# A change to a kernel

A Trainium2 kernel in raw Bass. Each change is traced through the code before it is run; then its result is given, and at the end why.

## The inputs

From the reference program:

~~~python
D_MODEL = 1024
BATCH = 1
SEQ = 256
DEPTH = 1
DEC_BATCH = 1
DEC_SEQ = 64
PAST_LEN = 512
CHUNK = 64
N_META = 16
N_HEADS = 8
N_KV = 2
Q_PER_KV = N_HEADS // N_KV
HEAD_DIM = 64
D_ATTN = N_HEADS * HEAD_DIM
D_KV = N_KV * HEAD_DIM
WINDOW = 128
WIN_CHUNKS = WINDOW // CHUNK
ROPE_DIM = HEAD_DIM // 4
ROPE_THETA = 500000.0
D_RNN = D_MODEL
N_RNN_BLOCKS = 8
RNN_BLOCK = D_RNN // N_RNN_BLOCKS
CONV_W = 4
LRU_C = 8.0
N_GROUPS = 4
EXPERTS_PER_GROUP = 4
N_EXPERTS = N_GROUPS * EXPERTS_PER_GROUP
TOP_K_INNER = 2
D_EXPERT = 512
ALPHA = (2 * DEPTH) ** 0.25
BETA = (8 * DEPTH) ** -0.25
LN_EPS = 1e-5
D_IN = D_ATTN + 2 * D_KV + 2 * D_RNN + 2 * D_MODEL
IN_SPLITS = (D_ATTN, D_ATTN + D_KV, D_ATTN + 2 * D_KV, D_ATTN + 2 * D_KV + D_RNN, D_ATTN + 2 * D_KV + 2 * D_RNN)
kernel_name = 'hybrid_swa_sink_rglru_hmoe_stream_step'
~~~

The reference program's inputs, by name, type and shape:

~~~text
x_prompt: float32 [1, 256, 1024]
x_sample: float32 [1, 64, 1024]
cache_meta_k: float32 [1, 1, 16, 2, 64]
cache_meta_v: float32 [1, 1, 16, 2, 64]
cache_win_k: float32 [1, 1, 128, 2, 64]
cache_win_v: float32 [1, 1, 128, 2, 64]
state_conv: float32 [1, 1, 3, 1024]
state_h: float32 [1, 1, 1024]
meta_tokens: float32 [16, 1024]
ln_in_g: float32 [1024]
ln_in_b: float32 [1024]
w_in: float32 [1, 1024, 4864]
b_gate: float32 [1, 2048]
attn_sinks: float32 [1, 8]
conv_w: float32 [1, 4, 1024]
conv_b: float32 [1, 1024]
w_rg_a: float32 [1, 8, 128, 128]
b_rg_a: float32 [1, 1024]
w_rg_x: float32 [1, 8, 128, 128]
b_rg_x: float32 [1, 1024]
lru_lambda: float32 [1, 1024]
w_branch_attn: float32 [1, 512, 1024]
w_branch_rnn: float32 [1, 1024, 1024]
w_out: float32 [1, 1024, 1024]
ln1_g: float32 [1, 1024]
ln1_b: float32 [1, 1024]
w_group: float32 [1, 1024, 4]
b_group: float32 [1, 4]
w_router: float32 [1, 1024, 4, 4]
b_router: float32 [1, 4, 4]
w_gate: float32 [1, 16, 1024, 512]
w_up: float32 [1, 16, 1024, 512]
w_down: float32 [1, 16, 512, 1024]
ln2_g: float32 [1, 1024]
ln2_b: float32 [1, 1024]
~~~

## The kernel

This version passes the check below. Parts that the changes do not touch are left out, as marked.

~~~python
from contextlib import ExitStack
import numpy as np
import concourse.bass as bass
from concourse import mybir
F32 = mybir.dt.float32
I32 = mybir.dt.int32
ALU = mybir.AluOpType
ACT = mybir.ActivationFunctionType
AX_X = mybir.AxisListType.X
P = 128
D = 1024
KD = D // P
SEQ, DEC, META = 256, 64, 16
NTOK = SEQ + DEC
# ... lines 15 to 18 left out
ROT = HD // 4
HALF = ROT // 2
# ... lines 21 to 23 left out
CONVW = 4
# ... lines 25 to 28 left out
NE = NG * EPG
# ... lines 30 to 32 left out
OUT_ROWS = (128, 128, DEC)
TP = META + SEQ
GAP = CONVW - 1
TW = TP + GAP + DEC
# ... lines 37 to 45 left out
RING = 6
# ... lines 47 to 51 left out
def const_layout():
    cols, at = {}, 0
# ... lines 54 to 95 left out
class Ring:
# ... lines 97 to 105 left out
    def claim(self, eng, name):
        _, free, n = self.sems(name)
# ... lines 108 to 110 left out
    def arrived(self, eng, name):
        full, _, n = self.sems(name)
        eng.wait_ge(full, n + 1)
        return self.bank(name)
    def emptied(self, eng, name):
        _, free, n = self.sems(name)
        eng.wait_ge(free, n + 1)
    def f_full(self, name):
        return self.sems(name)[0]
    def f_free(self, name):
        return self.sems(name)[1]
class Steps:
    def __init__(self, eng, sem):
        self.eng, self.sem, self.n = eng, sem, 0
# ... lines 125 to 128 left out
    def settle(self):
        self.eng.wait_ge(self.sem, self.n)
# ... lines 131 to 133 left out
CHUNKS = 5
# ... lines 135 to 138 left out
def chunk_blocks(c):
    if c == 4:
        return [(0, P), (P, DEC + META)]
    lo, hi, off = chunk_keys(c)
    out, at, end = [], 0, off + hi - lo
    while at < end:
        out.append((at, min(P, end - at)))
        at += P
    return out + [(end, META)]
def pe_fills():
# ... lines 149 to 157 left out
    gr = iter(range(KD))
    for c in range(CHUNKS + 1):
        if c < CHUNKS:
# ... lines 161 to 163 left out
        for _ in range(GR_AFTER[c]):
            m.append(("gr", next(gr)))
    for mm in range(KD):
        m += [("ga", mm), ("gr_gate", mm), ("pa", mm), ("pr", mm)]
    s.append("tail")
    for kind, j in OUT_ORDER:
        s += [(kind, j, h) for h in range(2)]
# ... lines 171 to 177 stand in the diff
        def sb(name, shape, dt=F32):
            return ctx.enter_context(nc.sbuf_tensor(name, shape, dt))
        def sem(name):
            return ctx.enter_context(nc.semaphore(name))
        EXP = KD * FE + KD * FE + KF * D
        slots = sb("expert_slots", [P, 3 * EXP])
        NWORK = 3 * D + KD * (NALL + META) + 2 * KD * NTOK + 4 * NTOK + 160
# ... lines 185 to 190 left out
        class Area:
            def __init__(self, tensor, base, end):
                self.t, self.at, self.end = tensor, base, end
            def take(self, *dims):
                n = int(np.prod(dims))
                ap = self.t[:, self.at:self.at + n]
                self.at += n
                assert self.at <= self.end, (self.at, self.end)
                if len(dims) == 2:
                    ap = ap.rearrange("p (a b) -> p a b", b=dims[1])
                if len(dims) == 3:
                    ap = ap.rearrange("p (a b c) -> p a b c", b=dims[1], c=dims[2])
                return ap
        def cst(name):
            return const[:, CC[name][0]:CC[name][1]]
        ident, before, ones = cst("ident"), cst("before"), cst("ones")
        scr = Area(slots, 0, 2 * EXP)
        qkv = scr.take(3, QKV)
        qT = scr.take(CHUNKS, 4 * CHUNK)
        kT = scr.take(NALL)
        kTs = scr.take(WIN + DEC + META)
        vM, vS, vW = scr.take(P), scr.take(P), scr.take(P)
        kW, kS = scr.take(P), scr.take(P)
        prob = [scr.take(4, 272), scr.take(4, 272)]
        pT = scr.take(3, 512)
        xpad = scr.take(KD, XPAD)
        xc = scr.take(KD, TW)
# ... lines 218 to 226 stand in the diff
                for i in range(3)]
        w_down = [slots[:, i * EXP + 2 * KD * FE:(i + 1) * EXP].rearrange("p (k f) -> p k f", f=D)
                  for i in range(3)]
        area = Area(work, 0, NWORK)
        rows = area.take(3, D)
        zT = area.take(KD, NALL + META)
        rnnT = area.take(KD, NTOK)
        attnT = area.take(4, NTOK)
        merged = area.take(KD, NTOK)
        z1T = rnnT
        ea = Area(work, 3 * D, NWORK)
        xg = [ea.take(D) for _ in range(3)]
        xT = [ea.take(KD, CAP) for _ in range(3)]
        yo = [ea.take(512) for _ in range(3)]
        th_a, hid_a, hT_a = ea.take(256), ea.take(256), ea.take(256)
        th_b, hid_b, hT_b, yo_b = ea.take(P), ea.take(P), ea.take(P), ea.take(256)
        gb = sb("norm_rows", [P, 2, D])
        mtmp = [[gb[:, i, NTOK * w:NTOK * w + NTOK] for w in range(2)] for i in range(2)]
        fin = Area(slots, 0, 3 * EXP)
        yg = [[fin.take(D) for _ in range(2)] for _ in range(3)]
# ... lines 247 to 253 left out
        mv = sm.take(3, 2)
        rstd = sm.take(3)
# ... lines 256 to 258 left out
        sp_t = [sm.take(KD) for _ in range(6)]
        mx, m_c, nm, es, rs, dn, rd = [sm.take(2, 4) for _ in range(7)]
# ... lines 261 to 267 left out
        weight = [sm.take(3) for _ in range(2)]
        exi, exo = rt.take(15), rt.take(15)
        g_top, tie_top, slot_f = rt.take(3), rt.take(3), rt.take(3)
        top, item_of, rank_of = ([rt.take(3) for _ in range(2)] for _ in range(3))
        g_hot, e_sel = rt.take(3, 4), rt.take(3, 4)
        hot = [rt.take(3, 4) for _ in range(2)]
        cross = rt.take(3, 4, 4)
        e_hot = [rt.take(3, NE) for _ in range(2)]
        e_sum2, rank, level, where = (rt.take(3, NE) for _ in range(4))
        count_e, ov, ov_end, base = (rt.take(NE) for _ in range(4))
        ov_cmp, ov_exp = rt.take(NOV, NE), rt.take(NOV)
        eps = cst("eps")
        def vc(name, i, n=1):
            return vcol[:, VEC[name][0] + i:VEC[name][0] + i + n]
        banks = [ctx.enter_context(nc.psum_tensor(f"bank{i}", [P, 512], F32)) for i in range(8)]
        names_m, names_s = pe_fills()
        M = Ring(banks[0:4], [sem(f"m_full{i}") for i in range(4)], [sem(f"m_free{i}") for i in range(4)], names_m)
        S = Ring(banks[4:8], [sem(f"s_full{i}") for i in range(4)], [sem(f"s_free{i}") for i in range(4)], names_s)
        TB, HB, TH, YB, BB = banks[0:2], banks[2:5], banks[5], banks[6], banks[7]
        z1_dram = nc.dram_tensor("z1_rows", [NTOK, D], F32, kind="Internal")
# ... lines 288 to 291 left out
        norm_in = sem("norm_in")
# ... lines 293 to 299 left out
        var_ready = sem("var_ready")
        std_ready = sem("std_ready")
        rows_ready = sem("rows_ready")
        scaled = sem("scaled")
# ... lines 304 to 315 stand in the diff
        kv_out = sem("kv_out")
        tail_out = sem("tail_out")
        z1_out = sem("z1_out")
        lg_exp_in, lg_exp = sem("lg_exp_in"), sem("lg_exp")
# ... lines 320 to 330 left out
        ha_full, ha_tanh, ha_half, ha_made = [sem(f"ha_{n}") for n in ("full", "tanh", "half", "made")]
# ... lines 332 to 334 left out
        hb_full, hb_tanh, hb_half, hb_made = [sem(f"hb_{n}") for n in ("full", "tanh", "half", "made")]
        htb_full, htb_made = sem("htb_full"), sem("htb_made")
        yb_full, yb_made, yb_out = sem("yb_full"), sem("yb_made"), sem("yb_out")
        y_written = sem("y_written")
        yg_in = [sem(f"yg_in{j}") for j in range(3)]
        out_done = sem("out_done")
        def word(eng, at, most):
            return eng.value_load(ctrl_i[0:1, at:at + 1] if isinstance(at, int) else ctrl_i[0:1, bass.ds(at, 1)],
# ... lines 343 to 367 left out
        def _(sp):
# ... lines 369 to 371 left out
            sp.dma_start(rows[:, 0, :], xp[0:P, :]).then_inc(x_in[0], 16)
            sp.dma_start(const[:], t["const"]).then_inc(const_in, 16)
            sp.dma_start(rows[:, 1, :], xp[P:2 * P, :]).then_inc(x_in[1], 16)
            sp.dma_start(rows[0:DEC, 2, :], xs).then_inc(x_in[2], 16)
            sp.dma_start(rows[DEC:DEC + META, 2, :], t["meta_tokens"]).then_inc(x_in[2], 16)
            def unit(u):
                if u >= RING:
                    unit_consumed(sp, u - RING)
                dst, done = ring[u % RING], unit_in[u % RING]
                wide = dst.rearrange("p (k n) -> p k n", n=256)
                if u == U_RG:
                    half = dst.rearrange("p (w n e) -> p w n e", w=2, e=P)
                    sp.dma_start(half[:, 0], t["w_rg_a"][0].rearrange("n c e -> c n e")).then_inc(done, 16)
                    sp.dma_start(half[:, 1], t["w_rg_x"][0].rearrange("n c e -> c n e")).then_inc(done, 16)
                elif u < U_MERGE:
                    col = 256 * u if u < U_RG else C_GR + 256 * (u - U_GR)
                    sp.dma_start(wide, w_in[:, :, col:col + 256]).then_inc(done, 16)
                elif u < U_OUT:
                    mp, kind = divmod(u - U_MERGE, 4)
                    cols = slice(256 * mp, 256 * mp + 256)
                    if kind < 2:
                        col = C_GL + D * kind + 256 * mp
                        sp.dma_start(wide, w_in[:, :, col:col + 256]).then_inc(done, 16)
                    elif kind == 2:
                        for g in range(NKV):
                            src = w_pa[256 * g:256 * g + 256, cols].rearrange("(c d) n -> d c n", d=HD)
                            sp.dma_start(wide[HD * g:HD * g + HD, 0:4], src).then_inc(done, 16)
                    else:
                        sp.dma_start(wide, w_pr[:, cols].rearrange("(k p) n -> p k n", p=P)).then_inc(done, 16)
                else:
                    c = 256 * (u - U_OUT)
                    sp.dma_start(wide, w_o[:, c:c + 256].rearrange("(k p) n -> p k n", p=P)).then_inc(done, 16)
            def load_hidden(e, s):
                src = (t["w_gate"][0, e:e + 1], t["w_up"][0, e:e + 1]) if isinstance(e, int) else \
                    (t["w_gate"][0, bass.ds(e, 1)], t["w_up"][0, bass.ds(e, 1)])
                sp.dma_start(w_gate[s], src[0].rearrange("o (k p) f -> p (o k) f", p=P)).then_inc(g_in[s], 16)
                sp.dma_start(w_up[s], src[1].rearrange("o (k p) f -> p (o k) f", p=P)).then_inc(u_in[s], 16)
            def load_down(e, s):
                src = t["w_down"][0, e:e + 1] if isinstance(e, int) else t["w_down"][0, bass.ds(e, 1)]
                sp.dma_start(w_down[s], src.rearrange("o (k p) f -> p (o k) f", p=P)).then_inc(d_in[s], 16)
            def expert(e, s):
                load_hidden(e, s)
                load_down(e, s)
            for u in range(U_MERGE + 8):
                unit(u)
            sp.wait_ge(rnn_made, 4)
            M.emptied(sp, ("PV", CHUNKS - 1))
            sp.wait_ge(tail_staged, 1)
            sp.wait_ge(kv_out, 16 * 6)
            expert(0, 0)
            for u in range(U_MERGE + 8, U_MERGE + 12):
                unit(u)
            expert(1, 1)
            for u in range(U_MERGE + 12, NUNIT):
                unit(u)
            for u in range(NUNIT - RING, NUNIT):
                unit_consumed(sp, u)
            expert(2, 2)
            with sp.Fori(1, NE // 3) as n:
                for s in range(3):
                    i = 3 * n + s
                    sp.wait_ge(hta_full, i - 2)
                    load_hidden(i, s)
                    sp.wait_ge(ya_full, i - 2)
                    load_down(i, s)
            sp.wait_ge(hta_full, NE - 3)
            load_hidden(NE - 1, 0)
            sp.wait_ge(ya_full, NE - 3)
            load_down(NE - 1, 0)
            sp.wait_ge(ctrl_done, 1)
            count = sp.value_load(ctrl_i[0:1, W_COUNT:W_COUNT + 1], min_val=0, max_val=NOV)
            with sp.If(count > 0):
                with sp.Fori(0, count) as v:
                    sp.wait_ge(ya_full, v + NE)
                    e = sp.value_load(ctrl_i[0:1, bass.ds(v, 1)], min_val=0, max_val=NE - 1)
                    expert(e, 1)
            for j, dst in enumerate((y_prompt[0, 0:P, :], y_prompt[0, P:SEQ, :], y_sample[0])):
                sp.wait_ge(rows_ready, 7 + j)
                sp.dma_start(dst, rows[0:OUT_ROWS[j], j, :]).then_inc(out_done, 16)
            sp.wait_ge(out_done, 48)
            sp.wait_ge(kv_out, 96)
            sp.wait_ge(tail_out, 64)
        @block.gpsimd
        def _(pool):
# ... lines 456 to 464 left out
            pool.dma_start(vrow[a:b, :], t["state_h"][0, 0].rearrange("(c p) -> c p", p=P)).then_inc(vec_in, 16)
# ... lines 466 to 471 left out
            pool.dma_start(kS[DEC:DEC + META, :], t["cache_meta_k"][0, 0].rearrange(flat)).then_inc(cache_in, 16)
            pool.dma_start(vS[DEC:DEC + META, :], t["cache_meta_v"][0, 0].rearrange(flat)).then_inc(cache_in, 16)
# ... lines 474 to 484 left out
            for j in range(3):
                n = TILE_ROWS[j]
                nc.gpsimd.tensor_scalar(rows[0:n, j, :], rows[0:n, j, :], ALPHA, None, ALU.mult).then_inc(scaled, 1)
            M.emptied(pool, ("qkv", 2, 2))
            pool.dma_start(vM[0:META, :], qkv[DEC:DEC + META, 2, QKV - P:QKV]).then_inc(vm_in, 16)
# ... lines 490 to 510 left out
            for j in range(3):
                n = OUT_ROWS[j]
                nc.gpsimd.tensor_scalar(rows[0:n, j, :], rows[0:n, j, :], ALPHA, None, ALU.mult).then_inc(rows_scaled2, 1)
# ... lines 514 to 529 left out
            for j in range(3):
                for k in range(2):
                    nc.gpsimd.indirect_dma_start(
                        out=yg[j][k][0:OUT_ROWS[j], :], out_offset=None, in_=y_dram[:, :],
                        in_offset=bass.IndirectOffsetOnAxis(ap=slot_i[0:OUT_ROWS[j], k, j:j + 1], axis=0))\
                        .then_inc(yg_in[j], 16)
        @block.tensor
        def _(pe):
# ... lines 538 to 545 left out
            for j in range(3):
                n = TILE_ROWS[j]
                pe.wait_ge(rows_ready, j + 1)
# ... lines 549 to 564 left out
            nc.tensor.transpose(b[:, 0:NVEC], vrow[0:NVEC, :], ident[0:NVEC, 0:NVEC]).then_inc(S.f_full("vec"), 1)
# ... lines 566 to 602 left out
            def scores(c):
                for g in range(4):
# ... lines 605 to 608 left out
                    if c < 4:
                        lo, hi, _ = chunk_keys(c)
# ... lines 611 to 615 left out
            def attend(c):
# ... lines 617 to 624 left out
                for i in range(len(blocks)):
                    M.emptied(pe, ("PT", c, i))
                if c == 0:
                    pe.wait_ge(vm_in, 16)
                for kv in range(NKV):
                    for half in range(2):
                        g = 2 * kv + half
                        for i, (at, n) in enumerate(blocks):
# ... lines 633 to 642 left out
            for name in (("QT", 0), ("QT", 1), ("QT", 2), "KT", "KS"):
                M.emptied(pe, name)
            gr = iter(range(KD))
            for c in range(CHUNKS + 1):
                if c < CHUNKS:
# ... lines 648 to 650 left out
                for _ in range(GR_AFTER[c]):
                    cc = next(gr)
                    chan(U_GR + cc // 2, cc, ("gr", cc), lambda k: zT[:, k, META:NALL], KD)
            for m in range(KD):
                u = U_MERGE + 4 * (m // 2)
                fills = ((0, "ga", lambda k: zT[:, k, META:NALL], KD), (1, "gr_gate", lambda k: zT[:, k, META:NALL], KD),
                         (2, "pa", lambda k: attnT[:, k, :], 4), (3, "pr", lambda k: rnnT[:, k, :], KD))
                for o, name, rhs, kk in fills:
# ... lines 659 to 665 stand in the diff
            nc.tensor.transpose(b[0:64, 0:P], stage, ident).then_inc(S.f_full("tail"), 1)
            pe.wait_ge(merge_made, KD)
            for kind, j in OUT_ORDER:
                n = OUT_ROWS[j]
                if kind == "z1T":
                    pe.wait_ge(rows_ready, 3 + j + 1)
# ... lines 672 to 685 left out
            for j in range(3):
                n = OUT_ROWS[j]
                for h in range(2):
                    S.emptied(pe, ("z1T", j, h))
# ... lines 690 to 711 left out
            def turn(i, s, n):
                pe.wait_ge(xg_in[s], 16 * (n + 1))
                wait_past(pe, xt_made, i)
                for h in range(2):
                    for k in range(4):
                        mm = nc.tensor.transpose(TB[h][:, k * CAP:k * CAP + CAP], xg[s][0:CAP, P * (4 * h + k):P * (4 * h + k) + P],
                                                 ident[0:CAP, 0:CAP])
# ... lines 719 to 724 left out
            def hidden(i, s, n):
                pe.wait_ge(xt_made, i + 1)
                pe.wait_ge(g_in[s], 16 * (n + 1))
                tiles(HB[s], slice(0, 256), lambda k: xT[s][:, k, 0:FIRST],
                      lambda k, j: w_gate[s][:, k, 256 * j:256 * j + 256], KD, FIRST)
                pe.wait_ge(u_in[s], 16 * (n + 1))
                tiles(HB[s], slice(256, 512), lambda k: xT[s][:, k, 0:FIRST],
                      lambda k, j: w_up[s][:, k, 256 * j:256 * j + 256], KD, FIRST).then_inc(ha_full, 1)
            def down(i, s, n):
                pe.wait_ge(d_in[s], 16 * (n + 1))
                pe.wait_ge(hta_made, i + 1)
                wait_past(pe, ya_made, i)
                tiles(YB, slice(0, 512), lambda k: hT_a[:, P * (k % 2) + FIRST * (k // 2):P * (k % 2) + FIRST * (k // 2) + FIRST],
                      lambda k, j: w_down[s][:, k, 512 * j:512 * j + 512], KF, FIRST).then_inc(ya_full, 1)
            def turn_hidden(i):
                pe.wait_ge(ha_made, i + 1)
                for h in range(2):
# ... lines 742 to 747 stand in the diff
                pe.wait_ge(hb_made, b + 1)
                nc.tensor.transpose(BB[:, 2 * P:3 * P], hid_b, ident).then_inc(htb_full, 1)
                pe.wait_ge(d_in[s], 16 * (n + 1))
                pe.wait_ge(htb_made, b + 1)
                tiles(BB, slice(0, 256), lambda k: hT_b[:, REST * k:REST * k + REST],
# ... lines 753 to 758 left out
            def round_of(n, first):
                for s in range(3):
                    i = 3 * n + s
                    hidden(i, s, n)
                    if not (first and s == 0):
                        down(i - 1, (s - 1) % 3, n if s else n - 1)
                    turn(i + 1, (s + 1) % 3, n + (s + 1) // 3)
                    maybe_rest(i, s, n)
                    turn_hidden(i)
            turn(0, 0, 0)
# ... lines 769 to 776 stand in the diff
            count, total = overflow_words(pe)
            with pe.If(count > 0):
                with pe.Fori(0, count) as v:
                    turn(v + NE, 1, v + NE // 3)
# ... lines 781 to 783 left out
                    down(v + NE, 1, v + NE // 3)
        @block.scalar
        def _(act):
            step = Steps(act, act_step)
            run = nc.scalar.activation
            def norm_rows_load(g, b):
                for i, name in enumerate((g, b)):
                    row = t[name] if len(t[name].shape) == 2 else t[name].rearrange("(o d) -> o d", o=1)
                    act.dma_start(gb[:, i, :], row.to_broadcast([P, D])).then_inc(norm_in, 16)
            def deviation(i, j, n):
                act.wait_ge(var_ready, 3 * i + j + 1)
                run(rstd[0:n, j:j + 1], mv[0:n, j, 1:2], ACT.Sqrt, bias=eps[0:n, :], scale=1.0).then_inc(std_ready, 1)
# ... lines 796 to 799 left out
            for j in range(3):
                n = TILE_ROWS[j]
                for h in range(2):
                    b = S.arrived(act, ("zT", j, h)).rearrange("p (k n) -> p k n", n=P)
                    if j == 2:
                        nc.scalar.copy(zT[:, 4 * h:4 * h + 4, 0:META], b[:, :, DEC:DEC + META])
                    at = META + P * j
                    nc.scalar.copy(zT[:, 4 * h:4 * h + 4, at:at + n], b[:, :, 0:n]).then_inc(S.f_free(("zT", j, h)), 1)
            for j in range(3):
                n = TILE_ROWS[j]
                for u in range(3):
# ... lines 811 to 816 left out
                    nc.scalar.copy(dst, src).then_inc(M.f_free(("qkv", j, u)), 1)
# ... lines 818 to 821 left out
            run(sp_t[1], sp_t[0], ACT.Exp, scale=-1.0).then_inc(lam_exp, 1)
            for c in range(KD):
                b = M.arrived(act, ("xr", c))
                nc.scalar.copy(xpad[:, c, GAP:GAP + TP], b[:, 0:TP])
                nc.scalar.copy(xpad[:, c, TP + 2 * GAP:XPAD], b[:, TP:NALL]).then_inc(M.f_free(("xr", c)), 1)
            for j in range(3):
                n = OUT_ROWS[j]
                b = M.arrived(act, ("QT", j)).rearrange("p (c x q) -> p x c q", c=4, q=CHUNK)
                for x in range(n // CHUNK):
                    cp = nc.scalar.copy(qT[:, 2 * j + x, :].rearrange("p (c q) -> p c q", q=CHUNK), b[:, x])
                cp.then_inc(M.f_free(("QT", j)), 1)
            b = M.arrived(act, "KT")
            nc.scalar.copy(kT, b[:, 0:NALL]).then_inc(M.f_free("KT"), 1)
            b = M.arrived(act, "KS")
            nc.scalar.copy(kTs, b[:, 0:WIN + DEC + META]).then_inc(M.f_free("KS"), 1)
            act.wait_ge(cols_ready, 1)
            for c in range(KD):
                b = M.arrived(act, ("r", c))
                step(run(th_r[:, c % 2, :], b[:, 0:TW], ACT.Tanh, bias=hba[:, c:c + 1], scale=0.5))
                act.wait_ge(act_step, step.n)
                run(dec[:, c, :], th_r[:, c % 2, :], ACT.Exp, bias=nsp4[:, c:c + 1], scale=nsp4[:, c:c + 1])\
                    .then_inc(M.f_free(("r", c)), 1)
                run(inp[:, c, :], th_r[:, c % 2, :], ACT.Tanh, bias=sp4[:, c:c + 1], scale=sp4[:, c:c + 1])
# ... lines 845 to 850 stand in the diff
                off = chunk_keys(c)[2] if c < 4 else 0
                for g in range(4):
                    b = S.arrived(act, ("S", c, g))
# ... lines 854 to 859 stand in the diff
                    exps(c)
                if c >= 1:
                    for i, (_, n) in enumerate(chunk_blocks(c - 1)):
                        b = M.arrived(act, ("PT", c - 1, i))
# ... lines 864 to 879 stand in the diff
                if m >= 2:
                    act.wait_ge(merge_made, m - 1)
                for w, name in enumerate(("ga", "gr_gate")):
                    b = M.arrived(act, (name, m))
                    run(mtmp[m % 2][w], b[:, 0:NTOK], ACT.Tanh, bias=hbg[:, KD * w + m:KD * w + m + 1], scale=0.5)\
                        .then_inc(M.f_free((name, m)), 1)
            act.wait_ge(merge_made, KD)
            norm_rows_load("ln1_g", "ln1_b")
            def turned(j):
                act.wait_ge(rows_ready, 3 + j + 1)
                n = OUT_ROWS[j]
                act.dma_start(z1_dram[P * j:P * j + n, :], rows[0:n, j, :]).then_inc(z1_out, 16)
                for h in range(2):
                    b = S.arrived(act, ("z1T", j, h)).rearrange("p (k n) -> p k n", n=P)
                    nc.scalar.copy(z1T[:, 4 * h:4 * h + 4, P * j:P * j + n], b[:, :, 0:n])\
                        .then_inc(S.f_free(("z1T", j, h)), 1)
# ... lines 896 to 903 left out
            run(exo, exi, ACT.Exp).then_inc(lg_exp, 1)
            def gate_tanh(i, s):
                act.wait_ge(ha_full, i + 1)
                run(th_a, HB[s][:, 0:256], ACT.Tanh, scale=0.5).then_inc(ha_tanh, 1)
            def rows_out(i, s, n):
                act.wait_ge(ya_full, i + 1)
                wait_past(act, y_out[s], 32 * n)
                nc.scalar.copy(yo[s], YB[:, :]).then_inc(ya_made, 1)
                act.wait_ge(ya_made, i + 1)
                for h in range(2):
                    cols = slice(512 * h, 512 * h + 512)
                    dst = y_dram[i * CAP:i * CAP + FIRST, cols] if isinstance(i, int) else \
                        y_dram[bass.ds(i * CAP, FIRST), cols]
                    act.dma_start(dst, yo[s][FIRST * h:FIRST * h + FIRST, :]).then_inc(y_out[s], 16)
            def rest(i, b):
                act.wait_ge(hb_full, b + 1)
                run(th_b, BB[:, 0:P], ACT.Tanh, scale=0.5).then_inc(hb_tanh, 1)
# ... lines 921 to 927 stand in the diff
                        y_dram[bass.ds(i * CAP + FIRST, REST), cols]
                    act.dma_start(dst, yo_b[REST * j:REST * j + REST, :]).then_inc(yb_out, 16)
            def maybe_rest(i):
                has, b = rest_words(act, i)
# ... lines 932 to 937 stand in the diff
                    gate_tanh(i, s)
                    if not (first and s == 0):
                        rows_out(i - 1, (s - 1) % 3, n if s else n - 1)
                    maybe_rest(i)
# ... lines 942 to 949 stand in the diff
            with act.If(count > 0):
                with act.Fori(0, count) as v:
                    gate_tanh(v + NE, 1)
                    rest(v + NE, total + v)
                    rows_out(v + NE, 1, v + NE // 3)
# ... lines 955 to 959 left out
            nc.scalar.copy(th_a[:, 0:1], ident[:, 0:1]).then_inc(y_written, 1)
            for j in range(3):
                deviation(2, j, OUT_ROWS[j])
        @block.vector
        def _(dve):
            step = Steps(dve, dve_step)
            V = nc.vector
            tt, stt, ts = V.tensor_tensor, V.scalar_tensor_tensor, V.tensor_scalar
            def alone(inst):
                step(inst)
                step.settle()
            def moments(j, n):
                for h in range(2):
                    step(V.bn_stats(stats[0:n, j, 6 * h:6 * h + 6], rows[0:n, j, 512 * h:512 * h + 512]))
# ... lines 974 to 987 stand in the diff
                    moments(j, TILE_ROWS[j])
                if j > 0:
                    normed(0, j - 1, TILE_ROWS[j - 1])
            b = S.arrived(dve, "vec")
            V.tensor_copy(vcol, b[:, 0:NVEC]).then_inc(S.f_free("vec"), 1)
            S.emptied(dve, "vec")
            alone(ts(sp_t[1], vc("lam", 0, KD), -1.0, None, ALU.mult))
            tt(sp_t[0], sp_t[1], vc("lam", 0, KD), ALU.max).then_inc(lam_ready, 1)
            step(ts(hba, vc("b_a", 0, KD), 0.5, None, ALU.mult))
            step(ts(hbx, vc("b_x", 0, KD), 0.5, None, ALU.mult))
            step(ts(hbg, vc("b_gate", 0, 2 * KD), 0.5, None, ALU.mult))
# ... lines 999 to 1005 stand in the diff
                    M.emptied(dve, ("qkv", j, u))
                heads = qkv[0:n, j, 0:(NH + NKV) * HD].rearrange("p (h d) -> p h d", d=HD)
                x1, x2 = heads[:, :, 0:HALF], heads[:, :, HALF:ROT]
                cos = cst("cos")[0:n, HALF * j:HALF * j + HALF].unsqueeze(1).to_broadcast([n, NH + NKV, HALF])
                sin = cst("sin")[0:n, HALF * j:HALF * j + HALF].unsqueeze(1).to_broadcast([n, NH + NKV, HALF])
                for out, a, b in ((0, x1, cos), (1, x2, sin), (2, x2, cos), (3, x1, sin)):
                    step(tt(rot[out][0:n], a, b, ALU.mult))
                step.settle()
                step(tt(x1, rot[0][0:n], rot[1][0:n], ALU.subtract))
                step.settle()
                tt(x2, rot[2][0:n], rot[3][0:n], ALU.add).then_inc(roped, 1)
                dve.wait_ge(roped, j + 1)
            dve.wait_ge(lam_exp, 1)
            alone(ts(sp_t[2], sp_t[1], 2.0, None, ALU.add))
            alone(V.reciprocal(sp_t[2], sp_t[2]))
            alone(tt(sp_t[2], sp_t[2], sp_t[1], ALU.mult))
            alone(tt(sp_t[3], sp_t[2], sp_t[2], ALU.mult))
            alone(ts(sp_t[4], sp_t[3], 1.0 / 17, None, ALU.mult))
            for k in (15, 13, 11, 9, 7, 5, 3):
                alone(stt(sp_t[4], sp_t[4], 1.0 / k, sp_t[3], ALU.add, ALU.mult))
            alone(stt(sp_t[4], sp_t[4], 1.0, sp_t[2], ALU.add, ALU.mult))
            alone(ts(sp_t[5], vc("lam", 0, KD), -1.0, 0.0, ALU.mult, ALU.max))
            alone(stt(sp_t[5], sp_t[4], 2.0, sp_t[5], ALU.mult, ALU.add))
            alone(ts(sp4, sp_t[5], 0.5 * LRU_C, None, ALU.mult))
            ts(nsp4, sp_t[5], -0.5 * LRU_C, None, ALU.mult).then_inc(cols_ready, 1)
            for c in range(0, KD, 2):
                for q in (c, c + 1):
                    M.emptied(dve, ("xr", q))
                    step(ts(xc[:, q, :], xpad[:, q, 0:TW], vc("conv_w", q), vc("conv_b", q), ALU.mult, ALU.add))
                for j in range(1, CONVW):
                    for q in (c, c + 1):
                        dve.wait_ge(dve_step, step.n if j == CONVW - 1 and q > c else step.n - 1)
                        inst = stt(xc[:, q, :], xpad[:, q, j:j + TW], vc("conv_w", KD * j + q), xc[:, q, :], ALU.mult, ALU.add)
                        if j < CONVW - 1:
                            step(inst)
                        else:
                            inst.then_inc(conv_made, 1)
            for c in range(0, KD, 2):
# ... lines 1044 to 1055 stand in the diff
                    step(V.memset(prob[1][:, :, 0:chunk_keys(3)[2]], 0.0))
                n = sum(k for _, k in chunk_blocks(c)) - (chunk_keys(c)[2] if c < 4 else 0)
                k = c % 2
                for g in range(4):
                    b = S.arrived(dve, ("S", c, g))
                    step(V.tensor_reduce(mx[:, k, g:g + 1], b[:, 0:n], AX_X, ALU.max))
                step.settle()
                alone(stt(m_c[:, k, :], mx[:, k, :], HD ** -0.5, sink, ALU.mult, ALU.max))
                alone(ts(nm[:, k, :], m_c[:, k, :], -1.0, None, ALU.mult))
                tt(m_c[:, k, :], sink, m_c[:, k, :], ALU.subtract).then_inc(max_ready, 1)
            def softmax_norm(c):
                k = c % 2
                dve.wait_ge(exp_made, c + 1)
                for g in range(4):
                    S.emptied(dve, ("S", c, g))
                alone(tt(dn[:, k, :], rs[:, k, :], es[:, k, :], ALU.add))
                alone(V.reciprocal(rd[:, k, :], dn[:, k, :]))
                n = sum(w for _, w in chunk_blocks(c))
# ... lines 1074 to 1081 stand in the diff
                    softmax_norm(c)
                if c >= 1:
# ... lines 1084 to 1110 stand in the diff
            V.tensor_copy(stage[:, 56:64], gate_i[:, :, TW - 1]).then_inc(tail_staged, 1)
            dve.wait_ge(zero_out, 16 * (NITEM - 1))
            dve.wait_ge(yb_out, 16)
            for m in range(KD):
                for w, (gate, proj) in enumerate((("ga", "pa"), ("gr_gate", "pr"))):
                    M.emptied(dve, (gate, m))
                    b = M.arrived(dve, (proj, m))
                    stt(mtmp[m % 2][w], mtmp[m % 2][w], 1.0, b[:, 0:NTOK], ALU.add, ALU.mult)\
                        .then_inc(M.f_free((proj, m)), 1)
                for proj in ("pa", "pr"):
                    M.emptied(dve, (proj, m))
                tt(merged[:, m, :], mtmp[m % 2][0], mtmp[m % 2][1], ALU.add).then_inc(merge_made, 1)
            b = S.arrived(dve, "tail")
            V.tensor_copy(stage_rows[0:64, :], b[0:64, 0:P]).then_inc(S.f_free("tail"), 1)
            dve.wait_ge(scaled, 3)
            for j in range(3):
                n = OUT_ROWS[j]
                for h in range(2):
                    half = rows[0:n, j, 512 * h:512 * h + 512]
                    b = S.arrived(dve, ("out", j, h))
                    stt(half, b[0:n, :], 0.5, half, ALU.mult, ALU.add).then_inc(S.f_free(("out", j, h)), 1)
                    S.emptied(dve, ("out", j, h))
                moments(j, n)
                normed(1, j, n)
            def bc(ap, *shape):
                return ap.to_broadcast([P, *shape])
            def first_max(src, top, hot):
                alone(V.tensor_reduce(top, src, AX_X, ALU.max))
                alone(tt(hot, src, bc(top.unsqueeze(2), 3, 4), ALU.is_equal))
                alone(tt(hot, hot, bc(cst("tie").unsqueeze(1), 3, 4), ALU.mult))
                alone(V.tensor_reduce(tie_top, hot, AX_X, ALU.max))
                alone(tt(hot, hot, bc(tie_top.unsqueeze(2), 3, 4), ALU.is_equal))
# ... lines 1143 to 1145 left out
            V.tensor_copy(logit[0:DEC, 2, :], b[0:DEC, 40:60]).then_inc(S.f_free("logits"), 1)
# ... lines 1147 to 1161 left out
            tt(exi[:, 12:15], top[1], top[0], ALU.subtract).then_inc(lg_exp_in, 1)
# ... lines 1163 to 1168 left out
            tt(e_sum, e_sum, bc(cst("valid").unsqueeze(2), 3, NE), ALU.mult).then_inc(chosen, 1)
# ... lines 1170 to 1178 left out
            V.tensor_copy(count_e, b[:, 3 * NE:4 * NE]).then_inc(S.f_free("ranks"), 1)
# ... lines 1180 to 1219 left out
            tt(ctrl_i[:, W_BEFORE:W_TOTAL], ov_end, ov, ALU.subtract).then_inc(ctrl_done, 1)
# ... lines 1221 to 1229 left out
            def silu(i, th, out, gate, up, tanh, half, made):
                dve.wait_ge(tanh, i + 1)
                stt(th, th, 1.0, gate, ALU.add, ALU.mult).then_inc(half, 1)
                dve.wait_ge(half, i + 1)
                stt(out, th, 0.5, up, ALU.mult, ALU.mult).then_inc(made, 1)
# ... lines 1235 to 1260 left out
            count, total = overflow_words(dve)
            with dve.If(count > 0):
                with dve.Fori(0, count) as v:
                    columns(v + NE, 1)
                    silu_first(v + NE, 1)
# ... lines 1266 to 1278 stand in the diff
          "b_group", "w_router", "b_router", "w_gate", "w_up", "w_down", "ln2_g", "ln2_b"]
OUTPUTS = [(1, SEQ, D), (1, DEC, D), (1, 1, META, NKV, HD), (1, 1, META, NKV, HD), (1, 1, WIN, NKV, HD),
           (1, 1, WIN, NKV, HD), (1, 1, GAP, D), (1, 1, D), (1, 1, DEC, NKV, HD), (1, 1, DEC, NKV, HD),
           (1, 1, GAP, D), (1, 1, D)]
def kernel(**inputs):
# ... lines 1284 to 1287 left out
    for name in INPUTS:
        arrays[f"in_{name}"] = np.ascontiguousarray(inputs[name])
# ... lines 1290 to 1296 left out
~~~

## The check

Each version is built for the chip and then run in the instruction-level simulator with its race detector on. The run must end, and the outputs must be finite and agree with the reference within bounds. A version can fail by a data race, a semaphore race, a deadlock, NaN or inf, wrong values, a read of memory that it has not written, or a refusal by the build. The simulator fills memory that was never written with NaN and refuses most reads of bytes that still belong to an earlier tile. The race detector takes semaphore waits and drains, with what follows from them, as order. Queue order serves between TensorE's matmuls and transposes, except in the row-tile case below; on another engine it does not order a compute instruction's write after an earlier compute instruction's read, whatever the distance. It also counts as data races, when nothing orders them, two engines on one PSUM bank and 32-partition quadrant, reads included; two matmuls from different row tiles of one tiling mode into one bank and quadrant; and two Pool instructions in which different Q7 cores both read or both write the same 16 partitions, the cores being counted from each operand's start partition. A wait on an engine's compute instruction covers its earlier compute instructions. Most reads of SBUF or PSUM bytes last written under another tensor's name are refused, padding included.

## Change 1, to the kernel above

~~~diff
--- before.py
+++ after.py
@@ -171,7 +171,8 @@
     s += ["logits", "ranks", "index"]
     return m, s
 OUT_ORDER = (("out", 0), ("out", 1), ("z1T", 0), ("out", 2), ("z1T", 1), ("z1T", 2))
-GR_AFTER = [2, 2, 1, 1, 2, 0]
+GR_AFTER = [4, 1, 1, 1, 1, 0]
+GELU_AT = [c for c in range(CHUNKS) if sum(GR_AFTER[:c]) < 4 <= sum(GR_AFTER[:c + 1])]
 def build(nc, t, outs):
     (y_prompt, y_sample, meta_k, meta_v, win_k, win_v, conv_p, h_p, new_k, new_v, conv_s, h_s) = outs
     with ExitStack() as ctx:
@@ -218,9 +219,11 @@
         dec = scr.take(KD, TW)
         inp = scr.take(KD, TW)
         gate_i = scr.take(KD, TW)
+        gel_at = scr.at
         th_r = scr.take(2, TW)
-        den = scr.take(2, TW)
-        gel = [scr.take(NTOK) for _ in range(2)]
+        asq = scr.take(2, TW)
+        rot_t = scr.take(4, 80)
+        gel = slots[:, gel_at:gel_at + 4 * NTOK].rearrange("p (c n) -> p c n", n=NTOK)
         ring = [slots[:, 2 * EXP + i * UNIT:2 * EXP + (i + 1) * UNIT] for i in range(RING)]
         w_gate = [slots[:, i * EXP:i * EXP + KD * FE].rearrange("p (k f) -> p k f", f=FE) for i in range(3)]
         w_up = [slots[:, i * EXP + KD * FE:i * EXP + 2 * KD * FE].rearrange("p (k f) -> p k f", f=FE)
@@ -304,12 +307,12 @@
         roped = sem("roped")
         side_keys = sem("side_keys")
         conv_made = sem("conv_made")
-        gate_prod = sem("gate_prod")
+        asq_made, gate_prod = sem("asq_made"), sem("gate_prod")
         sqrt_made = sem("sqrt_made")
         max_ready = sem("max_ready")
         exp_made = sem("exp_made")
         prob_ready = sem("prob_ready")
-        gelu_sq, gelu_cube, gelu_tanh = [sem(f"gelu_{n}") for n in ("sq", "cube", "tanh")]
+        gelu_sq, gelu_cube, gelu_tanh, gelu_done = [sem(f"gelu_{n}") for n in ("sq", "cube", "tanh", "done")]
         rnn_made = sem("rnn_made")
         tail_staged = sem("tail_staged")
         merge_made = sem("merge_made")
@@ -659,7 +662,7 @@
                     if m == 0 and o == 2:
                         M.emptied(pe, ("PV", CHUNKS - 1))
                     if m == 0 and o == 3:
-                        pe.wait_ge(rnn_made, 4)
+                        pe.wait_ge(rnn_made, 2)
                     chan(u + o, m, (name, m), rhs, kk)
             pe.wait_ge(tail_staged, 1)
             b = S.claim(pe, "tail")
@@ -742,6 +745,7 @@
                     mm = nc.tensor.transpose(TH[:, P * h:P * h + P], hid_a[:, P * h:P * h + P], ident)
                 mm.then_inc(hta_full, 1)
             def rest(s, n, b):
+                pe.wait_ge(yb_made, b + 1)
                 tiles(BB, slice(0, P), lambda k: xT[s][:, k, FIRST:CAP], lambda k, j: w_gate[s][:, k, P * j:P * j + P], KD, REST)
                 tiles(BB, slice(P, 2 * P), lambda k: xT[s][:, k, FIRST:CAP], lambda k, j: w_up[s][:, k, P * j:P * j + P], KD, REST)\
                     .then_inc(hb_full, 1)
@@ -769,8 +773,8 @@
             round_of(0, True)
             with pe.Fori(1, NE // 3) as n:
                 round_of(n, False)
+            down(NE - 2, 2, NE // 3 - 1)
             hidden(NE - 1, 0, NE // 3)
-            down(NE - 2, 2, NE // 3 - 1)
             maybe_rest(NE - 1, 0, NE // 3)
             turn_hidden(NE - 1)
             down(NE - 1, 0, NE // 3)
@@ -845,6 +849,11 @@
                 b = M.arrived(act, ("i", c))
                 run(gate_i[:, c, :], b[:, 0:TW], ACT.Tanh, bias=hbx[:, c:c + 1], scale=0.5)\
                     .then_inc(M.f_free(("i", c)), 1)
+                if c % 2:
+                    if c > 1:
+                        act.wait_ge(gate_prod, c // 2)
+                    M.emptied(act, ("r", c))
+                    run(asq[:, :, :], dec[:, c - 1:c + 1, :], ACT.Square).then_inc(asq_made, 1)
             def exps(c):
                 act.wait_ge(max_ready, c + 1)
                 n = sum(k for _, k in chunk_blocks(c))
@@ -854,6 +863,9 @@
                     run(prob[c % 2][:, g, off:n], b[:, 0:n - off], ACT.Exp, bias=nm[:, c % 2, g:g + 1], scale=HD ** -0.5,
                         accum_out=rs[:, c % 2, g:g + 1]).then_inc(S.f_free(("S", c, g)), 1)
                 run(es[:, c % 2, :], m_c[:, c % 2, :], ACT.Exp).then_inc(exp_made, 1)
+            def gelu_inner(h):
+                act.wait_ge(gelu_cube, h + 1)
+                run(gel, gel, ACT.Tanh, scale=(2.0 / np.pi) ** 0.5).then_inc(gelu_tanh, 1)
             gr = iter(range(KD))
             for c in range(CHUNKS + 1):
                 if c < CHUNKS:
@@ -864,16 +876,21 @@
                         if i == 0 and c >= 2:
                             M.arrived(act, ("PV", c - 2))
                         nc.scalar.copy(pT[0:n, i, :], b[0:n, :]).then_inc(M.f_free(("PT", c - 1, i)), 1)
+                if c == 0:
+                    act.wait_ge(gate_prod, 4)
+                    run(inp[:, :, :], inp[:, :, :], ACT.Sqrt, scale=0.25).then_inc(sqrt_made, 1)
+                if c == GELU_AT[0] + 1:
+                    gelu_inner(0)
                 for _ in range(GR_AFTER[c]):
                     cc = next(gr)
                     b = M.arrived(act, ("gr", cc))
-                    if cc >= 2:
-                        M.emptied(act, ("gr", cc - 2))
-                    run(gel[cc % 2], b[:, 0:NTOK], ACT.Square, scale=0.044715 ** 0.5).then_inc(gelu_sq, 1)
-                    act.wait_ge(gelu_cube, cc + 1)
-                    run(gel[cc % 2], gel[cc % 2], ACT.Tanh, scale=(2.0 / np.pi) ** 0.5).then_inc(gelu_tanh, 1)
-            act.wait_ge(gate_prod, 4)
-            run(inp[:, :, :], inp[:, :, :], ACT.Sqrt, scale=0.5).then_inc(sqrt_made, 1)
+                    nc.scalar.copy(rnnT[:, cc, :], b[:, 0:NTOK]).then_inc(M.f_free(("gr", cc)), 1)
+                    if cc % 4 == 3:
+                        M.emptied(act, ("gr", cc))
+                        if cc > 3:
+                            act.wait_ge(gelu_done, 1)
+                        run(gel, rnnT[:, cc - 3:cc + 1, :], ACT.Square, scale=0.044715 ** 0.5).then_inc(gelu_sq, 1)
+            gelu_inner(1)
             for m in range(KD):
                 if m == 0:
                     act.wait_ge(rows_ready, 3)
@@ -921,7 +938,7 @@
                 act.wait_ge(yb_full, b + 1)
                 act.wait_ge(yb_out, 16 + 64 * b)
                 nc.scalar.copy(yo_b, BB[:, 0:256]).then_inc(yb_made, 1)
-                act.wait_ge(yb_made, b + 1)
+                act.wait_ge(yb_made, b + 2)
                 for j in range(4):
                     cols = slice(256 * j, 256 * j + 256)
                     dst = y_dram[i * CAP + FIRST:(i + 1) * CAP, cols] if isinstance(i, int) else \
@@ -932,6 +949,7 @@
                 with act.If(has > 0):
                     rest(i, b)
             act.wait_ge(route_done, 1)
+            nc.scalar.copy(yo_b[:, 0:1], ident[:, 0:1]).then_inc(yb_made, 1)
             def round_of(n, first):
                 for s in range(3):
                     i = 3 * n + s
@@ -942,8 +960,8 @@
             round_of(0, True)
             with act.Fori(1, NE // 3) as n:
                 round_of(n, False)
+            rows_out(NE - 2, 2, NE // 3 - 1)
             gate_tanh(NE - 1, 0)
-            rows_out(NE - 2, 2, NE // 3 - 1)
             maybe_rest(NE - 1)
             rows_out(NE - 1, 0, NE // 3)
             count, total = overflow_words(act)
@@ -974,14 +992,14 @@
                 step.settle()
                 V.bn_aggr(mv[0:n, j, :], stats[0:n, j, :]).then_inc(var_ready, 1)
             def normed(i, j, n):
+                if j == 0:
+                    dve.wait_ge(norm_in, 32 * (i + 1))
+                dve.wait_ge(var_ready, 3 * i + j + 1)
+                step(stt(rows[0:n, j, :], rows[0:n, j, :], mv[0:n, j, 0:1], gb[0:n, 0, :], ALU.subtract, ALU.mult))
                 dve.wait_ge(std_ready, 3 * i + j + 1)
                 alone(V.reciprocal(rstd[0:n, j:j + 1], rstd[0:n, j:j + 1]))
-                dve.wait_ge(var_ready, 3 * i + j + 1)
-                alone(ts(rows[0:n, j, :], rows[0:n, j, :], mv[0:n, j, 0:1], rstd[0:n, j:j + 1], ALU.subtract, ALU.mult))
-                if j == 0:
-                    dve.wait_ge(norm_in, 32 * (i + 1))
-                alone(tt(rows[0:n, j, :], rows[0:n, j, :], gb[0:n, 0, :], ALU.mult))
-                tt(rows[0:n, j, :], rows[0:n, j, :], gb[0:n, 1, :], ALU.add).then_inc(rows_ready, 1)
+                stt(rows[0:n, j, :], rows[0:n, j, :], rstd[0:n, j:j + 1], gb[0:n, 1, :], ALU.mult, ALU.add)\
+                    .then_inc(rows_ready, 1)
             for j in range(4):
                 if j < 3:
                     dve.wait_ge(x_in[j], 16 if j < 2 else 32)
@@ -999,7 +1017,7 @@
             step(V.memset(xpad[:, :, 0:GAP], 0.0))
             states = vc("state_conv", 0, GAP * KD).rearrange("p (j c) -> p c j", c=KD)
             step(V.tensor_copy(xpad[:, :, TP + GAP:TP + 2 * GAP], states))
-            rot = [gel[0][:, 80 * i:80 * i + 80].rearrange("p (h d) -> p h d", d=HALF) for i in range(4)]
+            rot = [rot_t[:, i, :].rearrange("p (h d) -> p h d", d=HALF) for i in range(4)]
             for j in range(3):
                 n = TILE_ROWS[j]
                 for u in range(3):
@@ -1044,12 +1062,9 @@
                 for q in (c, c + 1):
                     M.emptied(dve, ("i", q))
                 two = slice(c, c + 2)
-                alone(ts(den[:, :, :], inp[:, two, :], 1.0, None, ALU.add))
-                step(V.reciprocal(den[:, :, :], den[:, :, :]))
                 step(stt(gate_i[:, two, :], gate_i[:, two, :], 1.0, xc[:, two, :], ALU.add, ALU.mult))
-                step.settle()
-                tt(inp[:, two, :], inp[:, two, :], den[:, :, :], ALU.mult).then_inc(gate_prod, 1)
-                dve.wait_ge(gate_prod, c // 2 + 1)
+                dve.wait_ge(asq_made, c // 2 + 1)
+                stt(inp[:, two, :], asq[:, :, :], 1.0, inp[:, two, :], ALU.add, ALU.mult).then_inc(gate_prod, 1)
             def softmax_max(c):
                 if c == 3:
                     M.arrived(dve, ("PT", 1, 0))
@@ -1074,8 +1089,31 @@
                 for g in range(4):
                     inst = ts(prob[k][:, g, 0:n], prob[k][:, g, 0:n], rd[:, k, g:g + 1], None, ALU.mult)
                 inst.then_inc(prob_ready, 1)
+            def recurrence(c):
+                if c == 0:
+                    dve.wait_ge(sqrt_made, 1)
+                two = slice(c, c + 2)
+                last = TP + GAP - 1
+                step(tt(inp[:, two, :], inp[:, two, :], gate_i[:, two, :], ALU.mult))
+                step(V.memset(dec[:, two, last:last + 1], 0.0))
+                step.settle()
+                alone(V.tensor_copy(inp[:, two, last:last + 1], vc("state_h", c, 2).unsqueeze(2)))
+                for q in (c, c + 1):
+                    step(V.tensor_tensor_scan(gate_i[:, q, :], dec[:, q, :], inp[:, q, :], 0.0, ALU.mult, ALU.add))
+            def gelu_cubes(h):
+                dve.wait_ge(gelu_sq, h + 1)
+                M.emptied(dve, ("gr", 4 * h + 3))
+                stt(gel, gel, 1.0, rnnT[:, 4 * h:4 * h + 4, :], ALU.add, ALU.mult).then_inc(gelu_cube, 1)
+            def branch(h):
+                four = slice(4 * h, 4 * h + 4)
+                dve.wait_ge(gelu_tanh, h + 1)
+                stt(rnnT[:, four, :], gel, 1.0, rnnT[:, four, :], ALU.add, ALU.mult).then_inc(gelu_done, 1)
+                dve.wait_ge(gelu_done, h + 1)
+                step.settle()
+                step(stt(rnnT[:, four, 0:SEQ], gate_i[:, four, META:TP], 0.5, rnnT[:, four, 0:SEQ], ALU.mult, ALU.mult))
+                stt(rnnT[:, four, SEQ:NTOK], gate_i[:, four, TP + GAP:TW], 0.5, rnnT[:, four, SEQ:NTOK], ALU.mult, ALU.mult)\
+                    .then_inc(rnn_made, 1)
             dve.wait_ge(sink_in, 32)
-            gr = iter(range(KD))
             for c in range(CHUNKS + 1):
                 if c < CHUNKS:
                     softmax_max(c)
@@ -1084,27 +1122,14 @@
                     b = M.arrived(dve, ("PV", c - 1))
                     V.tensor_copy(attnT[:, :, CHUNK * (c - 1):CHUNK * c], b[:, 0:256].rearrange("p (h q) -> p h q", q=CHUNK))\
                         .then_inc(M.f_free(("PV", c - 1)), 1)
-                for _ in range(GR_AFTER[c]):
-                    cc = next(gr)
-                    b = M.arrived(dve, ("gr", cc))
-                    dve.wait_ge(gelu_sq, cc + 1)
-                    stt(gel[cc % 2], gel[cc % 2], 1.0, b[:, 0:NTOK], ALU.add, ALU.mult).then_inc(gelu_cube, 1)
-                    dve.wait_ge(gelu_tanh, cc + 1)
-                    stt(rnnT[:, cc, :], gel[cc % 2], 1.0, b[:, 0:NTOK], ALU.add, ALU.mult).then_inc(M.f_free(("gr", cc)), 1)
-            dve.wait_ge(sqrt_made, 1)
-            for c in range(0, KD, 2):
-                two = slice(c, c + 2)
-                alone(tt(inp[:, two, :], inp[:, two, :], gate_i[:, two, :], ALU.mult))
-                last = TP + GAP - 1
-                step(V.memset(dec[:, two, last:last + 1], 0.0))
-                step(V.tensor_copy(inp[:, two, last:last + 1], vc("state_h", c, 2).unsqueeze(2)))
-                step.settle()
-                for q in (c, c + 1):
-                    step(V.tensor_tensor_scan(gate_i[:, q, :], dec[:, q, :], inp[:, q, :], 0.0, ALU.mult, ALU.add))
-                step.settle()
-                step(stt(rnnT[:, two, 0:SEQ], gate_i[:, two, META:TP], 0.5, rnnT[:, two, 0:SEQ], ALU.mult, ALU.mult))
-                stt(rnnT[:, two, SEQ:NTOK], gate_i[:, two, TP + GAP:TW], 0.5, rnnT[:, two, SEQ:NTOK], ALU.mult, ALU.mult)\
-                    .then_inc(rnn_made, 1)
+                if c < 4:
+                    recurrence(2 * c)
+                if c == GELU_AT[0] + 1:
+                    gelu_cubes(0)
+                if c == GELU_AT[0] + 2:
+                    branch(0)
+            gelu_cubes(1)
+            branch(1)
             for k, at in ((0, TP), (1, XPAD - GAP)):
                 V.tensor_copy(stage[:, 24 * k:24 * k + 24].rearrange("p (j c) -> p c j", c=KD), xpad[:, :, at:at + GAP])
             V.tensor_copy(stage[:, 48:56], gate_i[:, :, TP - 1])
@@ -1266,13 +1291,15 @@
                     rest(total + v)
                     hidden_columns(v + NE)
             dve.wait_ge(rows_scaled2, 3)
-            for j in range(3):
-                n = OUT_ROWS[j]
-                dve.wait_ge(yg_in[j], 32)
-                for k in range(2):
-                    alone(stt(rows[0:n, j, :], yg[j][k][0:n, :], weight[k][0:n, j:j + 1], rows[0:n, j, :], ALU.mult, ALU.add))
-                moments(j, n)
-                normed(2, j, n)
+            for j in range(4):
+                if j < 3:
+                    n = OUT_ROWS[j]
+                    dve.wait_ge(yg_in[j], 32)
+                    for k in range(2):
+                        alone(stt(rows[0:n, j, :], yg[j][k][0:n, :], weight[k][0:n, j:j + 1], rows[0:n, j, :], ALU.mult, ALU.add))
+                    moments(j, n)
+                if j > 0:
+                    normed(2, j - 1, OUT_ROWS[j - 1])
 INPUTS = ["x_prompt", "x_sample", "cache_meta_k", "cache_meta_v", "cache_win_k", "cache_win_v", "state_conv", "state_h",
           "meta_tokens", "ln_in_g", "ln_in_b", "w_in", "b_gate", "attn_sinks", "conv_w", "conv_b", "w_rg_a", "b_rg_a",
           "w_rg_x", "b_rg_x", "lru_lambda", "w_branch_attn", "w_branch_rnn", "w_out", "ln1_g", "ln1_b", "w_group",
~~~

### Trace

1. The hunks in order, without judgement.
- `GR_AFTER = [4, 1, 1, 1, 1, 0]`, new `GELU_AT`: the order of the "gr" fills in the M ring.
- Scratch: `den` and the two `gel` tiles go; `asq`, `rot_t` and a four-wide `gel` laid over `gel_at` come.
- Semaphores: `asq_made` and `gelu_done` added.
- PE wait before ("pr", 0): `rnn_made` 4 becomes 2.
- PE `rest`: waits `yb_made` b + 1. The PE tail puts `down(NE - 2)` before `hidden(NE - 1)`.
- ACT: `Square` into `asq` per channel pair; `gelu_inner`; sqrt moved into c == 0; gr copied to `rnnT`; `yb_made` waits shifted by one with an extra increment; tail reordered.
- DVE: `normed` fused; `rot` from `rot_t`; gate product without a reciprocal; `recurrence`, `gelu_cubes` and `branch` replace two loops.
- DVE final norm pipelined over j.

2. GR_AFTER. The sum is 4+1+1+1+1+0 = 8 = KD, so `next(gr)` runs eight times. `GELU_AT`: at c=0, 0 < 4 <= 4; at c=1, 4 < 4 is false. The list is [0]. So cubes(0) and inner(0) fall at c=1 and branch(0) at c=2. `pe_fills` reads the same table, so ring names and claims agree.

3. Scratch overlay. TP = 16+256 = 272 and TW = 272+3+64 = 339. `th_r` and `asq` take 678 each, 1356 columns in all. `gel` needs 4*320 = 1280, so it stays over those two and does not reach `rot_t`, which holds 4*80 with 80 = 10*8. The old total was 678+678+640 = 1996, the new one is 1676, so space falls. Does the first gelu Square overwrite live `asq` or `th_r`? The DVE reads of `asq` end at `gate_prod` 4, which ACT awaits at c == 0. The ACT reads of `th_r` precede the gr 3 copy, whose free semaphore ACT awaits with `M.emptied(act, ("gr", cc))`. Closed by those two waits.

4. Gate loop. At c=1 ACT waits ("r", 1) free, signalled by the Exp into `dec[1]`, then writes `asq`. At c=3 it first waits `gate_prod` 1, at c=7 `gate_prod` 3. DVE for pair 0 waits ("i", 0), ("i", 1), then `asq_made` 1, then increments `gate_prod`. ACT increments `asq_made` 1 without needing `gate_prod`, so no cycle starts. Since M free of ("i", q) follows the ACT Tanh into `inp`, `inp` is ready too. Values: with a = e^-x, tanh x * (1+a^2) = 1-a^2. The old tanh/(1+tanh) is (1-a^2)/2, times 0.5; the new form uses 0.25. Both give sqrt((1-a^2)/4).

5. Recurrence. c=0: DVE runs max(0), norm(0), then waits `sqrt_made` 1. ACT runs exps(0), waits `gate_prod` 4 (reached before softmax on DVE), then sqrt. No cycle. `gate_i` products were stepped and `softmax_max` settles them. The `tt` on `inp` is settled before the state copy; the copy is `alone` before the scans. `dec` was last read by the ACT Square, covered by `asq_made` 4. Pairs 0, 2, 4, 6 run at c = 0..3, all eight channels. Closed.

6. GELU. ACT copies gr 0..3 to `rnnT`, Square gives `gelu_sq` 1. DVE at c=1 waits it and gr 3 free, writes `gel`, `gelu_cube` 1. ACT's inner(0) comes after the PT(0) copies, and PV(0), which DVE needs before cubes(0), depends only on those copies: no cycle. Branch(0) at c=2 reads `gate_i` 0:4, scans of c=0 and c=1, after `step.settle()`. At cc=7 ACT waits `gelu_done` 1 before rewriting `gel`, so the DVE read of it is over. After the loop, cubes(1), inner(1) and branch(1) follow in turn. Each `branch` increments `rnn_made` once, on its last instruction.

7. Who waits on `rnn_made`? The removed loop `for c in range(0, KD, 2)` incremented it four times, once per pair. Now there are two increments, branch(0) and branch(1). The PE wait is changed to `pe.wait_ge(rnn_made, 2)`. On the sync queue, after `for u in range(U_MERGE + 8): unit(u)`, stands `sp.wait_ge(rnn_made, 4)`, and no hunk touches it. Could an unprinted line supply two more? The removed loop accounted for exactly the 4 that both waits asked for, and no printed line outside `branch` increments it. The final value is 2, and 4 is never reached.

8. Consequence. SP stops there, so `expert(0, 0)` and units U_MERGE+8 onward are never issued. PE merge m=0..3 uses units U_MERGE..U_MERGE+7; m=4 has u = U_MERGE + 8, whose weights do not arrive. PE, then ACT on ("ga", 4) and DVE in `M.emptied(dve, (gate, 4))`, all stand still.

9. Does anything fail before that? `normed`: the first `stt` rewrites `rows` after `var_ready`, which covers the `bn_stats` reads. `alone` on the reciprocal then settles that `stt` as well, and the second `stt` gives (x-mean)*g*rstd + b. In `deviation`, ACT's Sqrt waits only for `var_ready`. For j=0 `norm_in` 32*(i+1) precedes the gb read. New operands are SBUF tensors with [P,1] scalars, a form already used by the convolution. `rnnT` reads in PE at ("pr", 0) follow `rnn_made` 2, the last DVE write. No earlier fault.

10. The expert part lies past the hang. ACT's extra copy makes `yb_made` 1, so PE's first `rest` with b=0 passes and ACT's `rest` waits 2. `down(14)` before `hidden(15)` matches `rows_out(14)` before `gate_tanh(15)`. In the final norm, j runs to 3 and rows_ready still reaches 9. None of this is met first.

11. Weighing: the buffer, race and value suspicions of steps 3 to 6 and 9 close. The one fault is the stale SP wait for 4 against two increments. It depends on no timing, so the forecast is a hang during the merge phase.

Verdict before the run: it deadlocks (chance of passing: 3 in 100).

### Result

The version deadlocked.

~~~text
DeadlockException: Deadlock detected!
simulate(): machine quiescent with 7 timeline(s) still parked — deadlock:
  The program has branches, so an instruction said to be still to come may never run.
  Core 0: SP is stuck at I-96 (EventSemaphore, just before kernel.py:410): rnn_made (Sem155) is 2 and must be >= 4. Everything found on this core that adds to it has run; DVE I-4236 (TensorScalarPtr, kernel.py:1114) is the last in program order.
  Core 0: ACT is stuck at I-3192 (Activation, kernel.py:901): m_full3 (Sem103) is 19 and must be >= 20. PE I-1152 (Matmult, kernel.py:576) would add 1, but comes 8 instructions after I-1144, where PE is stuck; 3 more instructions would add to it.
  Core 0: PL is stuck at I-305 (DMACopy, kernel.py:506): s_free3 (Sem115) is 6 and must be >= 7. ACT I-3236 (TensorCopy, kernel.py:911) would add 1, but comes 25 instructions after I-3192, where ACT is stuck; 3 more instructions would add to it.
  Core 0: PE is stuck at I-1144 (EventSemaphore, just before kernel.py:576): unit_in2 (Sem131) is 64 and must be >= 80. SP I-102 (DMACopy, kernel.py:397) would add 16, but comes 5 instructions after I-96, where SP is stuck; 2 more instructions would add to it.
  Core 0: DVE is stuck at I-4280 (EventSemaphore, just before kernel.py:1143): m_free3 (Sem107) is 19 and must be >= 20. ACT I-3192 (Activation, kernel.py:901) would add 1, but ACT is stuck at it; 3 more instructions would add to it.
~~~

## Trying a fix

Step 7 found it: SP at I-96 has `rnn_made` at 2 and needs 4, while DVE I-4236, the last adder, has run. The other four parked engines follow from SP. SP must await both `branch` increments, so its count becomes 2, as on PE.

~~~diff
--- before.py
+++ after.py
@@ -418,5 +418,5 @@
             for u in range(U_MERGE + 8):
                 unit(u)
-            sp.wait_ge(rnn_made, 4)
+            sp.wait_ge(rnn_made, 2)
             M.emptied(sp, ("PV", CHUNKS - 1))
             sp.wait_ge(tail_staged, 1)
~~~

The second `branch` increment follows every scan and both gelu rounds, so a count of 2 still keeps `expert(0, 0)` off live scratch, beside the unchanged waits for PV, tail and kv. SP then issues the remaining units. The new risk lies in what the hang hid: the shifted `yb_made` counts, the reordered expert tail against left-out DVE lines, and the pipelined final norm. Their printed counts agree, so a pass is likely. Chance of passing: 86 in 100.

The patched version passed the check.

The run confirms that the SP count was the fault and that no second one lay behind it in the simulator; the patched version was not run on a chip. The patch cures the fault: SP still waits for the last write of `rnnT`, and nothing of the change is given up. The `yb_made` shift, the reordered expert tail and the pipelined final norm passed together, so none of them is proven alone.

## Why change 1 failed

A wait above the sum of all increments never passes; the rule comes from the code and the message. Before the change the per-pair loop supplied four increments, so the wait held `expert(0, 0)` back until that loop's last scratch reads. A chip would hang too: the Trainium skill's page "Debugging Trainium Hangs" lists an unsatisfiable set of semaphore waits as a cause.

The trace in hindsight. Steps 7 and 8 decided it and hold. One step is false: step 6 says that PV(0) "depends only on those copies", but `attend` also has `if c == 0:` with `pe.wait_ge(vm_in, 16)`; PV(0) was reached all the same. The failing run shows that steps 4 to 6 hide no earlier deadlock, since both `branch` increments ran. The pass of the patched version supports the expert and final-norm readings of step 10, which the failing run never reached. Step 2 rested partly on left-out lines of `pe_fills`.

To carry over. When a change alters how many increments a semaphore receives, for example by merging loop trips, recount every wait on that semaphore on every queue, the DMA-issuing one included, against the new total.
